# A change to a kernel

A Trainium2 kernel in raw Bass. Each change is traced through the code before it is run; then its result is given, and at the end why.

## The inputs

From the reference program:

~~~python
D_MODEL = 1024
BATCH = 1
SEQ = 256
DEPTH = 1
DEC_BATCH = 8
DEC_SEQ = 8
PAST_LEN = 2048
PAGE_SIZE = 128
HEAD_DIM = 64
N_Q_HEADS = 8
N_KV_HEADS = 2
GROUP = N_Q_HEADS // N_KV_HEADS
ATTN_WIDTH = N_Q_HEADS * HEAD_DIM
KV_WIDTH = N_KV_HEADS * HEAD_DIM
WINDOW = 128
ROPE_THETA = 500000.0
ROPE_DIM = HEAD_DIM // 4
CONV_WIDTH = D_MODEL - ATTN_WIDTH
CONV_K = 31
MIX_WIDTH = ATTN_WIDTH + CONV_WIDTH
IN_WIDTH = ATTN_WIDTH + 2 * KV_WIDTH + 2 * CONV_WIDTH
N_EXPERTS = 32
TOP_K = 4
D_FF = D_MODEL
SWIGLU_LIMIT = 7.0
SWIGLU_ALPHA = 1.702
MOE_BLOCK = 256
RMS_EPS = 1e-5
LN_EPS = 1e-5
kernel_name = "hymba_swa_sink_conformer_conv_moe_step"
_drawn_inputs = setup_inputs
def setup_inputs(seed: int = 0) -> dict:
    key = jax.random.key(seed)
    ks = jax.random.split(key, 24)
    f32 = jnp.float32
    nrm = lambda k, shape, s: jax.random.normal(k, shape, f32) * s
    return {
        "x_prompt": nrm(ks[0], (BATCH, SEQ, D_MODEL), 1.0),
        "x_sample": nrm(ks[1], (DEC_BATCH, DEC_SEQ, D_MODEL), 1.0),
        "cache_k": nrm(ks[2], (DEPTH, DEC_BATCH, WINDOW, N_KV_HEADS, HEAD_DIM), 1.0),
        "cache_v": nrm(ks[3], (DEPTH, DEC_BATCH, WINDOW, N_KV_HEADS, HEAD_DIM), 1.0),
        "state_conv": nrm(ks[4], (DEPTH, DEC_BATCH, CONV_K - 1, CONV_WIDTH), 0.5),
        "attn_norm_g": 1.0 + nrm(ks[5], (DEPTH, D_MODEL), 0.01),
        "w_in": nrm(ks[6], (DEPTH, D_MODEL, IN_WIDTH), D_MODEL ** -0.5),
        "attn_sinks": nrm(ks[7], (DEPTH, N_Q_HEADS), 0.5),
        "conv_w": nrm(ks[8], (DEPTH, CONV_K, CONV_WIDTH), CONV_K ** -0.5),
        "conv_b": nrm(ks[9], (DEPTH, CONV_WIDTH), 0.01),
        "conv_ln_g": 1.0 + nrm(ks[10], (DEPTH, CONV_WIDTH), 0.01),
        "conv_ln_b": nrm(ks[11], (DEPTH, CONV_WIDTH), 0.01),
        "w_out": nrm(ks[12], (DEPTH, MIX_WIDTH, D_MODEL), MIX_WIDTH ** -0.5),
        "ffn_norm_g": 1.0 + nrm(ks[13], (DEPTH, D_MODEL), 0.01),
        "router_w": nrm(ks[14], (DEPTH, D_MODEL, N_EXPERTS), D_MODEL ** -0.5),
        "router_b": nrm(ks[15], (DEPTH, N_EXPERTS), 0.01),
        "w1": nrm(ks[16], (DEPTH, N_EXPERTS, D_MODEL, 2 * D_FF), D_MODEL ** -0.5),
        "b1": nrm(ks[17], (DEPTH, N_EXPERTS, 2 * D_FF), 0.01),
        "w2": nrm(ks[18], (DEPTH, N_EXPERTS, D_FF, D_MODEL), D_FF ** -0.5),
        "b2": nrm(ks[19], (DEPTH, N_EXPERTS, D_MODEL), 0.01),
        "final_norm_g": 1.0 + nrm(ks[20], (D_MODEL,), 0.01),
    }
def setup_inputs(seed=0):
    import zlib
    import numpy as np
    out = dict(_drawn_inputs(seed))
    spreads = {}
    factors = {'attn_sinks': 8.0, 'b1': 8.0, 'b2': 8.0, 'final_norm_g': 5.882}
    for name, (base, spread) in spreads.items():
        noise = np.random.default_rng([zlib.crc32(name.encode()), seed]).standard_normal(out[name].shape)
        drawn = base * np.exp(spread * noise) if base else spread * noise
        out[name] = __import__('jax').numpy.asarray(drawn.astype(out[name].dtype))
    for name, factor in factors.items():
        out[name] = (out[name] * factor).astype(out[name].dtype)
    return out
~~~

## The kernel

This version passes the check below. Parts that the changes do not touch are left out, as marked.

~~~python
from contextlib import ExitStack
import concourse.bass as bass
from concourse import mybir
F32 = mybir.dt.float32
U32 = mybir.dt.uint32
I32 = mybir.dt.int32
ALU = mybir.AluOpType
ACT = mybir.ActivationFunctionType
AX = mybir.AxisListType
P = 128
D = 1024
KD = D // P
NT = 3
TOK = 320
TPAD = NT * P
PROMPT = 256
NB = 8
NS = 8
W = 128
HD = 64
G = 4
CW = 512
CJ = CW // P
TAPS = 31
CTX = TAPS - 1
E = 32
F = 1024
FT = F // P
SLOTS = 64
TOPK = 4
XB = 4
MAXB = 53
TRASH = 2 * TOK
EPS = 1e-5
LIMIT = 7.0
ALPHA = 1.702
C_ID, C_UP, C_ONE, C_ROT, C_IS = 0, 128, 256, 384, 512
C_IM = 640
C_IE = C_IM + MAXB
C_TK = C_IE + E
C_PAD = C_TK + NT
C_S1 = C_PAD + NT
C_S2 = C_S1 + 1
C_SG = C_S2 + 1
C_N = C_SG + G
A_COS, A_SIN = 0, TOK
A_CK = 2 * TOK
A_SK = A_CK + NT * 8
A_MP = A_SK + NT * 8
A_MS = A_MP + 2 * W
A_N = A_MS + 2 * 192
OUTS = 3 + 2 * (1 + NB) + 1 + NB
GROUPS = [(0, 4, 128, 0, 0), (1, 4, 128, 512, 1), (0, 4, 256, 1024, 2), (1, 4, 256, 2048, 4),
          (0, 2, 192, 3072, 6), (1, 2, 192, 3584, 7)]
def tables():
# ... lines 56 to 76 left out
    pos = np.concatenate([np.arange(PROMPT), np.tile(2048 + np.arange(NS), NB)]).astype(np.float32)
# ... lines 78 to 100 left out
def hybrid_step(nc, x_prompt, x_sample, cache_k, cache_v, state_conv, attn_norm_g, w_in, attn_sinks,
# ... lines 102 to 104 left out
    with ExitStack() as ctx:
        def sb(name, shape, dt=F32):
            return ctx.enter_context(nc.sbuf_tensor(name, shape, dt))
        def sem(name):
            return ctx.enter_context(nc.semaphore(name))
        def bc(ap, n):
            return ap.unsqueeze(len(ap.shape)).to_broadcast([*ap.shape, n])
        WA = sb("WA", [P, 16384])
        WB = sb("WB", [P, 16384])
# ... lines 114 to 138 left out
        SALL = c3
        C = sb("C", [P, C_N])
        ident = C[:, C_ID:C_ID + P]
        ones = C[:, C_ONE:C_ONE + P]
        X = sb("X", [P, NT, D])
        XT = sb("XT", [P, KD, TPAD])
        mixT = XT
        M1 = sb("M1", [P, 2752])
        A = M1[:, 0:A_N]
        kv = M1[:, 1344:2112].rearrange("p (i n) -> p i n", i=NT)
        sg = M1[:, 2112:2752].rearrange("p (j t) -> p j t", j=2)
        H = [M1[:, 0:1024], M1[:, 1024:2048]]
# ... lines 151 to 153 left out
        par = sb("par", [P, 28])
# ... lines 155 to 159 left out
        GT = M1[0:E, 2112:2112 + TPAD]
# ... lines 161 to 164 left out
        mx, nm, sd, rs, den = (small[:, 16 + 24 * n:40 + 24 * n].rearrange("p (g r) -> p g r", g=6) for n in range(5))
        cnt_i = sb("cnt_i", [1, 2 * E + 1], I32)
        gtab = sb("gtab", [SLOTS, MAXB], U32)
        stab = sb("stab", [P, MAXB], U32)
        wtab = sb("wtab", [P, MAXB])
        gcol = sb("gcol", [SLOTS, 1], U32)
        scol = sb("scol", [P, 1], U32)
        XTf = XT[:, :, :].rearrange("p k t -> p (k t)")
        Xf = X[:, :, :].rearrange("p i n -> p (i n)")
        lg = XTf[:, 0:96].rearrange("p (i e) -> p i e", i=NT)
        v8 = XTf[:, 96:120].rearrange("p (i k) -> p i k", i=NT)
# ... lines 176 to 178 left out
        gs = XTf[:, 144:147]
        mk = XTf[:, 148:160].rearrange("p (k i) -> p k i", k=TOPK)
        sk = XTf[:, 160:172].rearrange("p (k i) -> p k i", k=TOPK)
        oh = XTf[:, 192:576].rearrange("p (k i e) -> p k i e", k=TOPK, i=NT)
        tmp4 = XTf[:, 576:960].rearrange("p (k i e) -> p k i e", k=TOPK, i=NT)
        Mm = XTf[:, 960:1056].rearrange("p (i e) -> p i e", i=NT)
        Gg = XTf[:, 1056:1152].rearrange("p (i e) -> p i e", i=NT)
        rk = XTf[:, 1152:1248].rearrange("p (i e) -> p i e", i=NT)
        fl = XTf[:, 1248:1344].rearrange("p (i e) -> p i e", i=NT)
        bk = XTf[:, 1344:1440].rearrange("p (i e) -> p i e", i=NT)
        nb, inc, first, zero, cn = (XTf[:, 1440 + 32 * n:1472 + 32 * n] for n in range(5))
        ohm = XTf[:, 1600:1600 + 12 * MAXB].rearrange("p (k i m) -> p k i m", k=TOPK, i=NT)
        rhs = Xf[:, 0:24 * MAXB].rearrange("p (k i v m) -> p k i v m", k=TOPK, i=NT, v=2)
        ohs = Xf[:, 1280:2816].rearrange("p (k i s) -> p k i s", k=TOPK, i=NT)
        t1, inv, t2 = (XTf[:, 2300 + MAXB * n:2300 + MAXB * (n + 1)] for n in range(3))
        xg = Xf[0:SLOTS, 0:1024]
        xTe = Xf[:, 1024:1536]
        gate, lin = Xf[:, 1536:2048], Xf[:, 2048:2560]
        sig = Xf[:, 2560:3072]
        ysb = XTf[:, 0:512]
        swi = XTf[:, 512:1024]
        act_h = XTf[:, 1024:1536]
        hT = XTf[:, 1536:2048].rearrange("p (s h t) -> p s h t", s=4, h=2)
        sel = XTf[:, 2048:2304].rearrange("p (q s) -> p q s", q=4)
        fin = WA[:, 0:3072].rearrange("p (i n) -> p i n", i=NT)
        junk = WA[:, 3072:4096]
        gfin = WA[:, 4096:5120]
        b2_sb = WA[0:E, 5120:6144]
        PS = ctx.enter_context(nc.psum_tensor("PS", [P, 8, 512], F32))
        KVP = PS[:, 0:2, :].rearrange("p b n -> p (b n)")[:, 0:768].rearrange("p (i n) -> p i n", i=NT)
        consts_in, aconsts_in, x_in, rows_in = sem("consts_in"), sem("aconsts_in"), sem("x_in"), sem("rows_in")
        caches_in, late_in = sem("caches_in"), sem("late_in")
        ug_in = [sem("ug_in0"), sem("ug_in1")]
        kv_in, q_in, wout_in = sem("kv_in"), sem("q_in"), sem("wout_in")
        w1_in = [[sem(f"w1_in{u}{c}") for c in range(4)] for u in range(2)]
        w2_in = [sem("w2_in0"), sem("w2_in1")]
        tail_in = sem("tail_in")
        out_done, acc_init, y_out = sem("out_done"), sem("acc_init"), sem("y_out")
        h_out = [sem(f"h_out{i}") for i in range(NT)]
        names = ("pads early_tp par_ok st_ok pad_ok ssq_ok var_ok std_ok xn_ok xt_tp xt_v xt_a ug_done sg_ok a_ok "
                 "conv_ok kv_done kv_ok q_done q_ok rot_done rq_ok qT_ok krot_ok kT_tp kT_ok kc_tp kc_ok s_done s_evac nm_ok "
                 "exp_ok p_ok pt_done pt_ok o_done o_ok ln1 xc_ok sq_ok ln2 lnv_ok lns_ok z_ok mixc_ok "
                 "ct_tp ct_ok op_done x2_ok ssq2_ok var2_ok std2_ok h_ok h_tp hT_ok hT_used lg_done lgs_ok d_ok ge_ok m_ok g_ok rk_done an_ok "
                 "route_ok tab_done tab_ok gt_tp gt_ok vec act pool").split()
        S = {n: sem(n) for n in names}
        xg_ready, pool_step, xtp_ready, xT_ready = sem("xg_ready"), sem("pool_step"), sem("xtp_ready"), sem("xT_ready")
        gate_done, lin_done, g_ready, sig_ready = sem("gate_done"), sem("lin_done"), sem("g_ready"), sem("sig_ready")
        h_ready, htp_ready, hT_ready = sem("h_ready"), sem("htp_ready"), sem("hT_ready")
        yp_ready, y_ready, y_free, added = sem("yp_ready"), sem("y_ready"), sem("y_free"), sem("added")
        b1_in, vstep, turn, all_added, b2_in = (sem(n) for n in ("b1_in", "vstep", "turn", "all_added", "b2_in"))
        turned = sem("turned")
        fssq, fvar, fstd, b2_done, y_ok = sem("fssq"), sem("fvar"), sem("fstd"), sem("b2_done"), sem("y_ok")
        w1_v = w1.rearrange("l e (k p) n -> p (l e) k n", p=P)
        w2_v = w2.rearrange("l e (k p) n -> p (l e) k n", p=P)
        win_v = w_in[0].rearrange("(k p) n -> p k n", p=P)
        acc_t = acc_dram.rearrange("(i p h) n -> p i (h n)", p=P, h=2)
        nk_sv = nk_s[0].rearrange("b w h d -> b w (h d)")
        nv_sv = nv_s[0].rearrange("b w h d -> b w (h d)")
        def load_w1(eng, u, e, chunks=range(4)):
            for c in chunks:
                k0, n0 = 4 * (c % 2), F * (c // 2)
                src = w1_v[:, e, k0:k0 + 4, n0:n0 + F] if isinstance(e, int) else \
                    w1_v[:, bass.ds(e, 1), k0:k0 + 4, n0:n0 + F].rearrange("p o k n -> p (o k) n")
                eng.dma_start(w1buf[u][:, c], src).then_inc(w1_in[u][c], 16)
        def load_w2(eng, e):
            for c in range(2):
                src = w2_v[:, e, 4 * c:4 * c + 4, :] if isinstance(e, int) else \
                    w2_v[:, bass.ds(e, 1), 4 * c:4 * c + 4, :].rearrange("p o k n -> p (o k) n")
                eng.dma_start(w2buf[:, 4 * c:4 * c + 4, :], src).then_inc(w2_in[c], 16)
        def Hs(i):
            return H[i % 2]
        PT_ORDER = [(0, 0), (1, 0), (2, 0), (2, 1), (3, 0), (3, 1), (4, 0), (5, 0)]
        PT_BANK = [0, 1, 2, 3, 4, 3, 6, 7]
        PT_N = len(PT_ORDER)
        def pt_moves(n):
            g, kb = PT_ORDER[n]
            o, b = GROUPS[g][3], PT_BANK[n]
            if g < 4:
                return [(SALL[:, o + 512 * kb:o + 512 * kb + 512], PS[:, b, :])]
            return [(SALL[:, o:o + 256], PS[:, b, 0:256]), (SALL[0:64, o + 256:o + 512], PS[0:64, b, 256:512])]
        OB = [(1, 3), (4, 5), (0, 2)]
        BB = [(0, 1), (2, 4), (5, 6)]
        block = ctx.enter_context(nc.Block())
        @block.sync
        def _(sp):
            sp.dma_start(X[:, 0:2, :], x_prompt[0].rearrange("(i p) n -> p i n", p=P)).then_inc(x_in, 16)
            sp.dma_start(X[0:64, 2, :], x_sample.rearrange("b t n -> (b t) n")).then_inc(x_in, 16)
            for n in range(2):
                for o in (768, 1280):
                    o += 256 * n
                    sp.dma_start(win[:, :, o:o + 256], win_v[:, :, o:o + 256]).then_inc(ug_in[n], 16)
            sp.dma_start(win[:, :, 512:768], win_v[:, :, 512:768]).then_inc(kv_in, 16)
            sp.dma_start(win[:, :, 0:512], win_v[:, :, 0:512]).then_inc(q_in, 16)
            load_w1(sp, 0, 0, range(2))
            sp.wait_ge(S["q_done"], 4)
            load_w1(sp, 1, 1, range(3))
            sp.wait_ge(S["conv_ok"], CJ)
            sp.wait_ge(S["ct_tp"], 2)
            for h in range(2):
                sp.dma_start(wout[64 * h:64 * h + 64, 0:G, :],
                             w_out[0, 256 * h:256 * h + 256, :].rearrange("(g d) n -> d g n", g=G)).then_inc(wout_in, 16)
            sp.dma_start(wout[:, G:KD, :], w_out[0, 512:1024, :].rearrange("(j p) n -> p j n", p=P)).then_inc(wout_in, 16)
            sp.wait_ge(S["o_done"], 6)
            sp.wait_ge(S["mixc_ok"], CJ)
            load_w1(sp, 0, 0, range(2, 4))
            load_w1(sp, 1, 1, range(3, 4))
            sp.wait_ge(S["op_done"], NT)
            load_w2(sp, 0)
            sp.wait_ge(S["tab_ok"], 6)
            with sp.Fori(0, E // 2 - 1) as i:
                for u in range(2):
                    end = sp.value_load(cnt_i[0:1, bass.ds(2 * i + (E + u + 1), 1)], min_val=1, max_val=MAXB - 1)
                    sp.wait_ge(lin_done, end)
                    load_w1(sp, u, 2 * i + u + 2)
                    sp.wait_ge(yp_ready, end)
                    load_w2(sp, 2 * i + u + 1)
            end = sp.value_load(cnt_i[0:1, 2 * E - 1:2 * E], min_val=1, max_val=MAXB - 1)
            sp.wait_ge(lin_done, end)
            sp.wait_ge(yp_ready, end)
            load_w2(sp, E - 1)
            sp.dma_start(gfin, final_norm_g.partition_broadcast(P)).then_inc(tail_in, 16)
            sp.dma_start(b2_sb, b2[0]).then_inc(b2_in, 16)
            sp.wait_ge(all_added, 1)
            sp.dma_start(fin, acc_t).then_inc(tail_in, 16)
            for i in range(NT):
                sp.wait_ge(y_ok, i + 1)
                if i < 2:
                    sp.dma_start(y_prompt[0, P * i:P * i + P, :], fin[:, i, :]).then_inc(y_out, 16)
                else:
                    sp.dma_start(y_sample.rearrange("b t n -> (b t) n"), fin[0:64, i, :]).then_inc(y_out, 16)
            sp.wait_ge(y_out, 16 * NT)
        @block.scalar
        def _(act):
            step = [0]
            def own(ins):
                step[0] += 1
                ins.then_inc(S["act"], 1)
                act.wait_ge(S["act"], step[0])
# ... lines 317 to 342 left out
            act.wait_ge(S["early_tp"], 1)
            act.copy(par[:, :], PS[:, 7, 0:28]).then_inc(S["par_ok"], 1)
            act.copy(cwT[:, :, :], PS[:, 7, 32:32 + CJ * TAPS].rearrange("p (j t) -> p j t", j=CJ)).then_inc(S["par_ok"], 1)
            for j in range(CJ):
# ... lines 347 to 350 left out
            for k in range(1, KD, 2):
                act.wait_ge(S["xt_tp"], k + 1)
                act.activation(XT[:, k, :], PS[:, k, 0:TPAD], ACT.Copy, scale=par[:, k:k + 1]).then_inc(S["xt_a"], 1)
            for j in range(CJ):
                act.wait_ge(S["ug_done"], j + 1)
# ... lines 356 to 384 left out
            for j in range(CJ):
                act.wait_ge(S["z_ok"], j + 1)
                act.activation(mixT[:, G + j, 0:TOK], yc[:, j, :], ACT.Silu, scale=par[:, 20 + j:21 + j],
                               bias=par[:, 24 + j:25 + j]).then_inc(S["mixc_ok"], 1)
            for n in range(PT_N):
                act.wait_ge(S["pt_done"], n + 2 if n in (2, 4) else n + 1)
# ... lines 391 to 394 left out
                act.wait_ge(S["x2_ok"], 2 * i + 2)
                act.activation(junk2, X[:, i, :], ACT.Square, accum_out=ssq[:, i:i + 1]).then_inc(S["ssq2_ok"], 1)
                act.wait_ge(S["var2_ok"], i + 1)
                act.activation(std[:, i:i + 1], var[:, i:i + 1], ACT.Sqrt).then_inc(S["std2_ok"], 1)
            act.wait_ge(S["d_ok"], 1)
            act.activation(ge, ge, ACT.Exp).then_inc(S["ge_ok"], 1)
            act.wait_ge(S["gt_tp"], 1)
            act.copy(GT[:, :], PS[0:E, 5, 0:TPAD]).then_inc(S["gt_ok"], 1)
            act.wait_ge(S["tab_ok"], 6)
            total = act.value_load(cnt_i[0:1, 2 * E:2 * E + 1], min_val=E, max_val=MAXB - 1)
            with act.Fori(0, total) as m:
                act.wait_ge(g_ready, m + 1)
                act.activation(sig, gate, ACT.Sigmoid, scale=ALPHA).then_inc(sig_ready, 1)
                for c in range(2):
                    act.wait_ge(htp_ready, 2 * m + c + 1)
                    act.copy(hT[:, 2 * c:2 * c + 2], PS[:, 4 + c, 0:256].rearrange("p (s h t) -> p s h t", s=2, h=2))\
                        .then_inc(hT_ready, 1)
                act.wait_ge(y_free, m + 1)
                act.wait_ge(yp_ready, m + 1)
                act.activation(ysb, PS[:, 3, :], ACT.Copy, scale=wtab[:, bass.ds(m, 1)]).then_inc(y_ready, 1)
            for i in range(NT):
                act.wait_ge(fssq, 2 * i + 2)
# ... lines 417 to 420 left out
        def _(pe):
            mm = nc.tensor.matmul
            tp = nc.tensor.transpose
            def router(i):
                pe.wait_ge(S["h_ok"], i + 1)
                if i == 1:
                    pe.wait_ge(S["x2_ok"], 2)
                pair = [6, 7]
                if i:
                    pe.wait_ge(S["hT_ok"], i)
                for k in range(KD):
                    last = nc.tensor.transpose(PS[:, pair[k // 4], P * (k % 4):P * (k % 4) + P], Hs(i)[:, P * k:P * k + P], ident)
                last.then_inc(S["h_tp"], 1)
                pe.wait_ge(S["hT_ok"], i + 1)
                if i == 0:
                    pe.wait_ge(late_in, 32)
                    pe.wait_ge(S["x2_ok"], 2)
                for k in range(KD):
                    last = nc.tensor.matmul(PS[:, 1, E * i:E * i + E], hTr[:, k, :], rw[:, k, :], start=(k == 0), stop=(k == KD - 1))
                last.then_inc(S["lg_done"], 1)
            pe.wait_ge(consts_in, 16)
            pe.wait_ge(rows_in, 16 * 7)
            tp(PS[:, 7, 0:28], par_rows, ident[0:28, 0:28])
            for j in range(CJ):
                tp(PS[:, 7, 32 + TAPS * j:32 + TAPS * (j + 1)], cw_rows[:, P * j:P * j + P], ident[0:TAPS, 0:TAPS])
            for j in range(CJ):
                for q in range(2):
                    o = 256 * (j % 2) + 120 * q
                    last = tp(PS[:, 5 + j // 2, o:o + 120], st_rows[:, q, P * j:P * j + P], ident[0:120, 0:120])
            last.then_inc(S["early_tp"], 1)
            pe.wait_ge(S["xn_ok"], NT)
            for k in range(KD):
                if k == 4:
                    pe.wait_ge(S["st_ok"], CJ)
                    pe.wait_ge(S["par_ok"], 2)
                for i in range(NT):
                    last = tp(PS[:, k, P * i:P * i + P], xn[:, i, P * k:P * k + P], ident)
                last.then_inc(S["xt_tp"], 1)
            pe.wait_ge(S["xt_v"], KD // 2)
            pe.wait_ge(S["xt_a"], KD // 2)
            for j in range(CJ):
                if j % 2 == 0:
                    pe.wait_ge(ug_in[j // 2], 32)
                for n, o in enumerate((768, 1280)):
                    for k in range(KD):
                        last = mm(PS[:, 2 * j + n, 0:TOK], win[:, k, o + P * j:o + P * j + P], XT[:, k, 0:TOK],
                                  start=(k == 0), stop=(k == KD - 1))
# ... lines 468 to 534 left out
            for j in range(CJ):
                pe.wait_ge(S["sq_ok"], j + 1)
                mm(PS[:, 5, 0:TOK], ones, sg[:, j % 2, :], start=(j == 0), stop=(j == CJ - 1)).then_inc(S["ln2"], 1)
            def turn_p(n):
                g, kb = PT_ORDER[n]
                _, R, K, o, _ = GROUPS[g]
# ... lines 541 to 552 left out
                last.then_inc(S["pt_done"], 1)
            def values(n, bank, first_kb, last_kb):
                g, kb = PT_ORDER[n]
                h, o = GROUPS[g][0], GROUPS[g][3]
                hp = slice(64 * h, 64 * h + 64)
                pe.wait_ge(S["pt_ok"], n + 1)
                return mm(PS[hp, bank, :], kv[:, kb, P + 64 * h:P + 64 * h + 64], SALL[:, o + 512 * kb:o + 512 * kb + 512],
                          start=first_kb, stop=last_kb)
# ... lines 561 to 592 left out
            for i in range(NT):
                for n in range(2):
                    for k in range(KD):
                        last = mm(PS[:, OB[i][n], :], mixT[:, k, P * i:P * i + P], wout[:, k, 512 * n:512 * n + 512],
                                  start=(k == 0), stop=(k == KD - 1))
                last.then_inc(S["op_done"], 1)
                if i >= 1:
# ... lines 600 to 610 left out
            for i in range(NT):
                last = tp(PS[0:E, 5, P * i:P * i + P], Gg[:, i, :], ident)
            last.then_inc(S["gt_tp"], 1)
            pe.wait_ge(S["route_ok"], 1)
            for n in range(TOPK * NT):
                k, i = n // NT, n % NT
                last = mm(PS[:, 1, 0:2 * MAXB], ohs[:, k, i, :], rhs[:, k, i, :, :].rearrange("p v m -> p (v m)"),
                          start=(n == 0), stop=(n == TOPK * NT - 1))
            last.then_inc(S["tab_done"], 1)
            pe.wait_ge(S["tab_ok"], 6)
            pe.wait_ge(b1_in, 16)
            with pe.Fori(0, E // 2) as i:
                for u in range(2):
                    nblk = pe.value_load(cnt_i[0:1, bass.ds(2 * i + u, 1)], min_val=1, max_val=XB + 1)
                    at = pe.value_load(cnt_i[0:1, bass.ds(E + 2 * i + u, 1)], min_val=0, max_val=MAXB - 2)
                    with pe.Fori(0, nblk) as b:
                        m = at + b
                        pe.wait_ge(xg_ready, 16 * m + 16)
                        pe.sem_inc(turned, 1)
                        for k in range(KD):
                            last = tp(PS[:, 0, SLOTS * k:SLOTS * k + SLOTS], xg[:, P * k:P * k + P], ident[0:SLOTS, 0:SLOTS])
                        last.then_inc(xtp_ready, 1)
                        pe.wait_ge(xT_ready, m + 1)
                        for s, done in ((0, gate_done), (1, lin_done)):
                            for n in range(2):
                                mm(PS[64 * n:64 * n + 64, 1 + s, :], sel[:, 2 * s + n, :], b1q[:, :], start=True, stop=False)
                            for k in range(KD):
                                c = 2 * s + k // 4
                                if k % 4 == 0:
                                    pe.wait_ge(w1_in[u][c], 16 * i + 16)
                                for n in range(2):
                                    last = mm(PS[64 * n:64 * n + 64, 1 + s, :], xTe[:, SLOTS * k:SLOTS * k + SLOTS],
                                              w1buf[u][:, c, k % 4, 512 * n:512 * n + 512], start=False, stop=(k == KD - 1))
                            last.then_inc(done, 1)
                        for c in range(2):
                            pe.wait_ge(h_ready, 2 * m + c + 1)
                            for s in range(2):
                                o = P * (2 * c + s)
                                last = tp(PS[:, 4 + c, P * s:P * s + P], act_h[:, o:o + P], ident)
                            last.then_inc(htp_ready, 1)
                        for c in range(2):
                            pe.wait_ge(w2_in[c], 16 * (2 * i + u) + 16)
                        for s in range(4):
                            if s % 2 == 0:
                                pe.wait_ge(hT_ready, 2 * m + s // 2 + 1)
                            for h in range(2):
                                for n in range(2):
                                    last = mm(PS[64 * n:64 * n + 64, 3, :], hT[:, s, h, :], w2buf[:, 4 * h + s, 512 * n:512 * n + 512],
                                              start=(s == 0 and h == 0), stop=(s == 3 and h == 1))
                        last.then_inc(yp_ready, 1)
            pe.wait_ge(S["gt_ok"], 1)
            pe.wait_ge(b2_in, 16)
# ... lines 663 to 667 left out
        def _(dve):
            v = nc.vector
            step = [0]
            def own(ins):
                step[0] += 1
                ins.then_inc(S["vec"], 1)
                dve.wait_ge(S["vec"], step[0])
# ... lines 675 to 684 left out
            for k in range(0, KD, 2):
                dve.wait_ge(S["xt_tp"], k + 1)
                v.tensor_scalar(XT[:, k, :], PS[:, k, 0:TPAD], par[:, k:k + 1], None, ALU.mult).then_inc(S["xt_v"], 1)
            dve.wait_ge(caches_in, 16 * 3)
            for n in range(4):
# ... lines 690 to 697 left out
            ys = yc[:, :, PROMPT:TOK].rearrange("p j (b t) -> p j b t", b=NB)
            def gated(j):
                dve.wait_ge(S["sg_ok"], j + 1)
                v.tensor_tensor(aP[:, j, CTX:CTX + PROMPT], PS[:, 2 * j, 0:PROMPT], sg[:, j % 2, 0:PROMPT], ALU.mult)
                v.tensor_tensor(aS[:, j, :, CTX:CTX + NS], PS[:, 2 * j, PROMPT:TOK].rearrange("p (b t) -> p b t", b=NB),
                                sg[:, j % 2, PROMPT:TOK].rearrange("p (b t) -> p b t", b=NB), ALU.mult).then_inc(S["a_ok"], 1)
# ... lines 704 to 759 left out
            for g, (h, R, K, o, bank) in enumerate(GROUPS):
# ... lines 761 to 763 left out
                own(v.reciprocal(den[:, g, 0:R], den[:, g, 0:R]))
                v.tensor_tensor(s, s, bc(den[:, g, 0:R], K), ALU.mult).then_inc(S["p_ok"], 1)
            for n, bank in enumerate((0, 2)):
                dve.wait_ge(S["o_done"], 2 * n + 2)
# ... lines 768 to 773 left out
            dve.wait_ge(out_done, 16 * OUTS)
            def finish_rows(i):
                for n in range(2):
                    v.tensor_tensor(X[:, i, 512 * n:512 * n + 512], PS[:, OB[i][n], :], X[:, i, 512 * n:512 * n + 512], ALU.add)\
                        .then_inc(S["x2_ok"], 1)
                dve.wait_ge(S["ssq2_ok"], i + 1)
                v.tensor_scalar(var[:, i:i + 1], ssq[:, i:i + 1], 1.0 / D, EPS, ALU.mult, ALU.add).then_inc(S["var2_ok"], 1)
                dve.wait_ge(S["std2_ok"], i + 1)
                own(v.reciprocal(rstd[:, i:i + 1], std[:, i:i + 1]))
                if i == 2:
                    dve.wait_ge(h_out[0], 16)
                    dve.wait_ge(S["h_tp"], 1)
                v.tensor_scalar(Hs(i), X[:, i, :], rstd[:, i:i + 1], None, ALU.mult).then_inc(S["h_ok"], 1)
            def turn_rows(i):
                dve.wait_ge(S["h_tp"], i + 1)
                if i:
                    dve.wait_ge(S["lg_done"], i)
                v.tensor_tensor(hTr[:, :, :], PS[:, 6:8, :].rearrange("p b (k t) -> p (b k) t", k=4), bc(par[:, 8:16], P), ALU.mult)\
                    .then_inc(S["hT_ok"], 1)
# ... lines 793 to 805 left out
            step[0] += 1
            v.tensor_tensor(ge, v8[:, :, 0:TOPK], v8[:, :, 0:1].to_broadcast([P, NT, TOPK]), ALU.subtract).then_inc(S["d_ok"], 1)
            dve.wait_ge(S["vec"], step[0])
            own(v.tensor_copy(idf, i8[:, :, 0:TOPK]))
# ... lines 810 to 833 left out
            for b in range(2, XB + 1):
                v.scalar_tensor_tensor(fl, rk, float(SLOTS * b), fl, ALU.is_ge, ALU.add).then_inc(S["vec"], 1)
                v.scalar_tensor_tensor(nb, cn, float(SLOTS * b), nb, ALU.is_gt, ALU.add).then_inc(S["vec"], 1)
                step[0] += 2
                dve.wait_ge(S["vec"], step[0])
            own(v.tensor_tensor_scan(inc, nb, zero, 0.0, ALU.add, ALU.add))
            own(v.tensor_tensor(first, inc, nb, ALU.subtract))
            v.tensor_copy(cnt_i[0:1, 0:E], nb[0:1, :]).then_inc(S["tab_ok"], 1)
            v.tensor_copy(cnt_i[0:1, E:2 * E], first[0:1, :]).then_inc(S["tab_ok"], 1)
            v.tensor_copy(cnt_i[0:1, 2 * E:2 * E + 1], inc[0:1, E - 1:E]).then_inc(S["tab_ok"], 1)
            v.tensor_tensor(bk, fl, first.unsqueeze(1).to_broadcast([P, NT, E]), ALU.add)
            own(v.scalar_tensor_tensor(rk, fl, -float(SLOTS), rk, ALU.mult, ALU.add))
# ... lines 846 to 848 left out
            own(v.tensor_reduce(mk, tmp4[:, :, :, :], AX.X, ALU.add))
            for k in range(TOPK):
                last = v.tensor_tensor(tmp4[:, k], oh[:, k], rk, ALU.mult)
            own(last)
            v.tensor_reduce(sk, tmp4[:, :, :, :], AX.X, ALU.add)
            own(v.tensor_tensor(mk, mk, C[:, C_PAD:C_PAD + NT].unsqueeze(1).to_broadcast([P, TOPK, NT]), ALU.add))
            dve.wait_ge(acc_init, 16 * NT)
            for k in range(TOPK):
                v.tensor_tensor(ohm[:, k], C[:, C_IM:C_IM + MAXB].unsqueeze(1).to_broadcast([P, NT, MAXB]), bc(mk[:, k, :], MAXB),
                                ALU.is_equal)
                last = v.tensor_tensor(ohs[:, k], C[:, C_IS:C_IS + P].unsqueeze(1).to_broadcast([P, NT, P]), bc(sk[:, k, :], P),
                                       ALU.is_equal)
            own(last)
            for k in range(TOPK):
                v.tensor_tensor(rhs[:, k, :, 0, :], ohm[:, k], bc(C[:, C_TK:C_TK + NT], MAXB), ALU.mult)
                last = v.tensor_tensor(rhs[:, k, :, 1, :], ohm[:, k], bc(ge[:, :, k], MAXB), ALU.mult)
            last.then_inc(S["route_ok"], 1)
            dve.wait_ge(S["tab_done"], 1)
            v.tensor_copy(wtab[:, :], PS[:, 1, MAXB:2 * MAXB]).then_inc(S["tab_ok"], 1)
            own(v.tensor_copy(t1, PS[:, 1, 0:MAXB]))
            v.tensor_scalar(inv, t1, 0.0, C[:, C_S1:C_S1 + 1], ALU.is_equal, ALU.mult)
            v.tensor_scalar(gtab[:, :], t1[0:SLOTS], -1.0, 0.0, ALU.add, ALU.max).then_inc(S["tab_ok"], 1)
            own(v.tensor_scalar(t2, t1, 2.0, C[:, C_S2:C_S2 + 1], ALU.mult, ALU.add))
            v.tensor_tensor(stab[:, :], t2, inv, ALU.add).then_inc(S["tab_ok"], 1)
            dve.wait_ge(S["tab_ok"], 6)
            with dve.Fori(0, E) as e:
                nblk = dve.value_load(cnt_i[0:1, bass.ds(e, 1)], min_val=1, max_val=XB + 1)
                at = dve.value_load(cnt_i[0:1, bass.ds(E + e, 1)], min_val=0, max_val=MAXB - 2)
                with dve.Fori(0, nblk) as b:
                    m = at + b
                    v.tensor_copy(sel, bc(C[:, bass.ds(4 * e + C_ID, 4)], SLOTS))
                    dve.wait_ge(xtp_ready, m + 1)
                    v.tensor_tensor(xTe.rearrange("p (k s) -> p k s", k=KD), PS[:, 0, :].rearrange("p (k s) -> p k s", k=KD),
                                    bc(par[:, 8:16], SLOTS), ALU.mult).then_inc(xT_ready, 1)
                    dve.wait_ge(gate_done, m + 1)
                    v.tensor_scalar(gate, PS[:, 1, :], LIMIT, None, ALU.min).then_inc(g_ready, 1)
                    dve.wait_ge(sig_ready, m + 1)
                    v.tensor_tensor(swi, gate, sig, ALU.mult).then_inc(vstep, 1)
                    dve.wait_ge(lin_done, m + 1)
                    for c in range(2):
                        o = slice(256 * c, 256 * c + 256)
                        v.tensor_scalar(lin[:, o], PS[:, 2, o], LIMIT, -LIMIT, ALU.min, ALU.max).then_inc(vstep, 1)
                    for c in range(2):
                        o = slice(256 * c, 256 * c + 256)
                        dve.wait_ge(vstep, 3 * m + c + 2)
                        v.scalar_tensor_tensor(act_h[:, o], lin[:, o], 1.0, swi[:, o], ALU.add, ALU.mult).then_inc(h_ready, 1)
            dve.wait_ge(tail_in, 32)
            for i in range(NT):
                dve.wait_ge(b2_done, i + 1)
                for n in range(2):
                    f = fin[:, i, 512 * n:512 * n + 512]
                    v.tensor_tensor(f, PS[:, BB[i][n], :], f, ALU.add).then_inc(fssq, 1)
                dve.wait_ge(fvar, 2 * i + 1)
                v.tensor_scalar(var[:, i:i + 1], ssq[:, i:i + 1], 1.0 / D, EPS, ALU.mult, ALU.add).then_inc(fvar, 1)
                dve.wait_ge(fstd, i + 1)
                own(v.reciprocal(rstd[:, i:i + 1], std[:, i:i + 1]))
                v.scalar_tensor_tensor(fin[:, i, :], fin[:, i, :], rstd[:, i:i + 1], gfin, ALU.mult, ALU.mult).then_inc(y_ok, 1)
        @block.gpsimd
        def _(pool):
# ... lines 908 to 944 left out
            pool.wait_ge(out_done, 16 * OUTS)
            pool.sem_inc(turn, 1)
            for i in range(NT):
                pool.wait_ge(S["x2_ok"], 2 * i + 2)
                pool.dma_start(acc_t[:, i, :], X[:, i, :]).then_inc(acc_init, 16)
                pool.wait_ge(S["h_ok"], i + 1)
                pool.dma_start(h_dram[P * i:P * i + P, :], Hs(i)).then_inc(h_out[i], 16)
            pool.wait_ge(S["tab_ok"], 6)
            for i in range(NT):
                pool.wait_ge(h_out[i], 16)
            pool.wait_ge(acc_init, 16 * NT)
            total = pool.value_load(cnt_i[0:1, 2 * E:2 * E + 1], min_val=E, max_val=MAXB - 1)
            hmax = pool.to_reg(TPAD - 1)
            amax = pool.to_reg(2 * TPAD - 1)
            def gather(m):
                g.indirect_dma_start(out=xg, out_offset=None, in_=h_dram[:, :],
                                     in_offset=bass.IndirectOffsetOnAxis(ap=gcol[:, 0:1], axis=0),
                                     bounds_check=hmax, oob_is_err=True).then_inc(xg_ready, 16)
            pool.sem_inc(y_free, 1)
            g.tensor_copy(gcol[:, :], gtab[:, 0:1]).then_inc(turn, 1)
            pool.wait_ge(turn, 2)
            gather(0)
            with pool.Fori(0, total) as m:
                pool.wait_ge(xg_ready, 16 * m + 16)
                pool.wait_ge(xtp_ready, m + 1)
                pool.sem_inc(turn, 1)
                g.tensor_copy(gcol[:, :], gtab[:, bass.ds(m + 1, 1)]).then_inc(turn, 1)
                g.tensor_copy(scol[:, :], stab[:, bass.ds(m, 1)]).then_inc(turn, 1)
                pool.wait_ge(turn, 3 * m + 5)
                pool.sem_inc(pool_step, 1)
                gather(m + 1)
                pool.wait_ge(y_ready, m + 1)
                pool.sem_inc(pool_step, 1)
                g.indirect_dma_start(out=acc_dram[:, :], out_offset=bass.IndirectOffsetOnAxis(ap=scol[:, 0:1], axis=0),
                                     in_=ysb, in_offset=None, bounds_check=amax, oob_is_err=True,
                                     compute_op=ALU.add).then_inc(added, 16)
                pool.wait_ge(added, 16 * m + 16)
                pool.sem_inc(y_free, 1)
            pool.wait_ge(xg_ready, 16 * total + 16)
            pool.sem_inc(all_added, 1)
_INS = ["x_prompt", "x_sample", "cache_k", "cache_v", "state_conv", "attn_norm_g", "w_in", "attn_sinks",
        "conv_w", "conv_b", "conv_ln_g", "conv_ln_b", "w_out", "ffn_norm_g", "router_w", "router_b",
        "w1", "b1", "w2", "b2", "final_norm_g"]
_OUTS = [(1, PROMPT, D), (NB, NS, D), (1, 1, W, 2, HD), (1, 1, W, 2, HD), (1, 1, CTX, CW),
         (1, NB, W, 2, HD), (1, NB, W, 2, HD), (1, NB, CTX, CW)]
def kernel(**inputs):
    import numpy as _np
    import concourse.bacc as _bacc
# ... lines 993 to 997 left out
    for name, a in [*((n, inputs[n]) for n in _INS), ("consts", consts), ("aconsts", aconsts)]:
        a = _np.ascontiguousarray(a)
        arrays[f"in_{name}_dram"] = a
        args.append(nc.dram_tensor(f"in_{name}_dram", a.shape, _mybir.dt.from_np(a.dtype), kind="ExternalInput").ap())
    for i, shape in enumerate(_OUTS):
        args.append(nc.dram_tensor(f"out_{i}_dram", shape, F32, kind="ExternalOutput").ap())
    args.append(nc.dram_tensor("h_rows", (TPAD, D), F32, kind="Internal").ap())
    args.append(nc.dram_tensor("acc_rows", (2 * TPAD, D // 2), F32, kind="Internal").ap())
# ... lines 1006 to 1009 left out
~~~

## The check

Each version is built for the chip and then run in the instruction-level simulator with its race detector on. The run must end, and the outputs must be finite and agree with the reference within bounds. A version can fail by a data race, a semaphore race, a deadlock, NaN or inf, wrong values, a read of memory that it has not written, or a refusal by the build. The simulator fills memory that was never written with NaN and refuses most reads of bytes that still belong to an earlier tile.

## Change 1, to the kernel above

~~~diff
--- before.py
+++ after.py
@@ -29,7 +29,7 @@
 SLOTS = 64
 TOPK = 4
 XB = 4
-MAXB = 53
+MAXB = 54
 TRASH = 2 * TOK
 EPS = 1e-5
 LIMIT = 7.0
@@ -189,7 +189,7 @@
         nb, inc, first, zero, cn = (XTf[:, 1440 + 32 * n:1472 + 32 * n] for n in range(5))
         ohm = XTf[:, 1600:1600 + 12 * MAXB].rearrange("p (k i m) -> p k i m", k=TOPK, i=NT)
         rhs = Xf[:, 0:24 * MAXB].rearrange("p (k i v m) -> p k i v m", k=TOPK, i=NT, v=2)
-        ohs = Xf[:, 1280:2816].rearrange("p (k i s) -> p k i s", k=TOPK, i=NT)
+        ohs = Xf[:, 1296:2832].rearrange("p (k i s) -> p k i s", k=TOPK, i=NT)
         t1, inv, t2 = (XTf[:, 2300 + MAXB * n:2300 + MAXB * (n + 1)] for n in range(3))
         xg = Xf[0:SLOTS, 0:1024]
         xTe = Xf[:, 1024:1536]
@@ -224,7 +224,7 @@
         xg_ready, pool_step, xtp_ready, xT_ready = sem("xg_ready"), sem("pool_step"), sem("xtp_ready"), sem("xT_ready")
         gate_done, lin_done, g_ready, sig_ready = sem("gate_done"), sem("lin_done"), sem("g_ready"), sem("sig_ready")
         h_ready, htp_ready, hT_ready = sem("h_ready"), sem("htp_ready"), sem("hT_ready")
-        yp_ready, y_ready, y_free, added = sem("yp_ready"), sem("y_ready"), sem("y_free"), sem("added")
+        sel_ready, yp_ready, y_ready, y_free, added = sem("sel_ready"), sem("yp_ready"), sem("y_ready"), sem("y_free"), sem("added")
         b1_in, vstep, turn, all_added, b2_in = (sem(n) for n in ("b1_in", "vstep", "turn", "all_added", "b2_in"))
         turned = sem("turned")
         fssq, fvar, fstd, b2_done, y_ok = sem("fssq"), sem("fvar"), sem("fstd"), sem("b2_done"), sem("y_ok")
@@ -257,7 +257,7 @@
                 return [(SALL[:, o + 512 * kb:o + 512 * kb + 512], PS[:, b, :])]
             return [(SALL[:, o:o + 256], PS[:, b, 0:256]), (SALL[0:64, o + 256:o + 512], PS[0:64, b, 256:512])]
         OB = [(1, 3), (4, 5), (0, 2)]
-        BB = [(0, 1), (2, 4), (5, 6)]
+        BB = [(1, 2), (4, 5), (6, 7)]
         block = ctx.enter_context(nc.Block())
         @block.sync
         def _(sp):
@@ -287,12 +287,12 @@
             sp.wait_ge(S["tab_ok"], 6)
             with sp.Fori(0, E // 2 - 1) as i:
                 for u in range(2):
-                    end = sp.value_load(cnt_i[0:1, bass.ds(2 * i + (E + u + 1), 1)], min_val=1, max_val=MAXB - 1)
+                    end = sp.value_load(cnt_i[0:1, bass.ds(2 * i + (E + u + 1), 1)], min_val=1, max_val=MAXB - 2)
                     sp.wait_ge(lin_done, end)
                     load_w1(sp, u, 2 * i + u + 2)
                     sp.wait_ge(yp_ready, end)
                     load_w2(sp, 2 * i + u + 1)
-            end = sp.value_load(cnt_i[0:1, 2 * E - 1:2 * E], min_val=1, max_val=MAXB - 1)
+            end = sp.value_load(cnt_i[0:1, 2 * E - 1:2 * E], min_val=1, max_val=MAXB - 2)
             sp.wait_ge(lin_done, end)
             sp.wait_ge(yp_ready, end)
             load_w2(sp, E - 1)
@@ -401,7 +401,7 @@
             act.wait_ge(S["gt_tp"], 1)
             act.copy(GT[:, :], PS[0:E, 5, 0:TPAD]).then_inc(S["gt_ok"], 1)
             act.wait_ge(S["tab_ok"], 6)
-            total = act.value_load(cnt_i[0:1, 2 * E:2 * E + 1], min_val=E, max_val=MAXB - 1)
+            total = act.value_load(cnt_i[0:1, 2 * E:2 * E + 1], min_val=E, max_val=MAXB - 2)
             with act.Fori(0, total) as m:
                 act.wait_ge(g_ready, m + 1)
                 act.activation(sig, gate, ACT.Sigmoid, scale=ALPHA).then_inc(sig_ready, 1)
@@ -438,6 +438,10 @@
                 for k in range(KD):
                     last = nc.tensor.matmul(PS[:, 1, E * i:E * i + E], hTr[:, k, :], rw[:, k, :], start=(k == 0), stop=(k == KD - 1))
                 last.then_inc(S["lg_done"], 1)
+            def turn_x():
+                for k in range(KD):
+                    last = tp(PS[:, 0, SLOTS * k:SLOTS * k + SLOTS], xg[:, P * k:P * k + P], ident[0:SLOTS, 0:SLOTS])
+                last.then_inc(xtp_ready, 1)
             pe.wait_ge(consts_in, 16)
             pe.wait_ge(rows_in, 16 * 7)
             tp(PS[:, 7, 0:28], par_rows, ident[0:28, 0:28])
@@ -619,18 +623,19 @@
             last.then_inc(S["tab_done"], 1)
             pe.wait_ge(S["tab_ok"], 6)
             pe.wait_ge(b1_in, 16)
+            pe.wait_ge(xg_ready, 16)
+            turn_x()
             with pe.Fori(0, E // 2) as i:
                 for u in range(2):
                     nblk = pe.value_load(cnt_i[0:1, bass.ds(2 * i + u, 1)], min_val=1, max_val=XB + 1)
-                    at = pe.value_load(cnt_i[0:1, bass.ds(E + 2 * i + u, 1)], min_val=0, max_val=MAXB - 2)
+                    at = pe.value_load(cnt_i[0:1, bass.ds(E + 2 * i + u, 1)], min_val=0, max_val=MAXB - 3)
                     with pe.Fori(0, nblk) as b:
                         m = at + b
-                        pe.wait_ge(xg_ready, 16 * m + 16)
+                        pe.wait_ge(xT_ready, m + 1)
+                        pe.wait_ge(xg_ready, 16 * m + 32)
                         pe.sem_inc(turned, 1)
-                        for k in range(KD):
-                            last = tp(PS[:, 0, SLOTS * k:SLOTS * k + SLOTS], xg[:, P * k:P * k + P], ident[0:SLOTS, 0:SLOTS])
-                        last.then_inc(xtp_ready, 1)
-                        pe.wait_ge(xT_ready, m + 1)
+                        turn_x()
+                        pe.wait_ge(sel_ready, m + 1)
                         for s, done in ((0, gate_done), (1, lin_done)):
                             for n in range(2):
                                 mm(PS[64 * n:64 * n + 64, 1 + s, :], sel[:, 2 * s + n, :], b1q[:, :], start=True, stop=False)
@@ -871,15 +876,17 @@
             own(v.tensor_scalar(t2, t1, 2.0, C[:, C_S2:C_S2 + 1], ALU.mult, ALU.add))
             v.tensor_tensor(stab[:, :], t2, inv, ALU.add).then_inc(S["tab_ok"], 1)
             dve.wait_ge(S["tab_ok"], 6)
+            def gain_x():
+                v.tensor_tensor(xTe.rearrange("p (k s) -> p k s", k=KD), PS[:, 0, :].rearrange("p (k s) -> p k s", k=KD),
+                                bc(par[:, 8:16], SLOTS), ALU.mult).then_inc(xT_ready, 1)
+            dve.wait_ge(xtp_ready, 1)
+            gain_x()
             with dve.Fori(0, E) as e:
                 nblk = dve.value_load(cnt_i[0:1, bass.ds(e, 1)], min_val=1, max_val=XB + 1)
-                at = dve.value_load(cnt_i[0:1, bass.ds(E + e, 1)], min_val=0, max_val=MAXB - 2)
+                at = dve.value_load(cnt_i[0:1, bass.ds(E + e, 1)], min_val=0, max_val=MAXB - 3)
                 with dve.Fori(0, nblk) as b:
                     m = at + b
-                    v.tensor_copy(sel, bc(C[:, bass.ds(4 * e + C_ID, 4)], SLOTS))
-                    dve.wait_ge(xtp_ready, m + 1)
-                    v.tensor_tensor(xTe.rearrange("p (k s) -> p k s", k=KD), PS[:, 0, :].rearrange("p (k s) -> p k s", k=KD),
-                                    bc(par[:, 8:16], SLOTS), ALU.mult).then_inc(xT_ready, 1)
+                    v.tensor_copy(sel, bc(C[:, bass.ds(4 * e + C_ID, 4)], SLOTS)).then_inc(sel_ready, 1)
                     dve.wait_ge(gate_done, m + 1)
                     v.tensor_scalar(gate, PS[:, 1, :], LIMIT, None, ALU.min).then_inc(g_ready, 1)
                     dve.wait_ge(sig_ready, m + 1)
@@ -892,6 +899,8 @@
                         o = slice(256 * c, 256 * c + 256)
                         dve.wait_ge(vstep, 3 * m + c + 2)
                         v.scalar_tensor_tensor(act_h[:, o], lin[:, o], 1.0, swi[:, o], ALU.add, ALU.mult).then_inc(h_ready, 1)
+                    dve.wait_ge(xtp_ready, m + 2)
+                    gain_x()
             dve.wait_ge(tail_in, 32)
             for i in range(NT):
                 dve.wait_ge(b2_done, i + 1)
@@ -953,7 +962,7 @@
             for i in range(NT):
                 pool.wait_ge(h_out[i], 16)
             pool.wait_ge(acc_init, 16 * NT)
-            total = pool.value_load(cnt_i[0:1, 2 * E:2 * E + 1], min_val=E, max_val=MAXB - 1)
+            total = pool.value_load(cnt_i[0:1, 2 * E:2 * E + 1], min_val=E, max_val=MAXB - 2)
             hmax = pool.to_reg(TPAD - 1)
             amax = pool.to_reg(2 * TPAD - 1)
             def gather(m):
@@ -961,18 +970,23 @@
                                      in_offset=bass.IndirectOffsetOnAxis(ap=gcol[:, 0:1], axis=0),
                                      bounds_check=hmax, oob_is_err=True).then_inc(xg_ready, 16)
             pool.sem_inc(y_free, 1)
-            g.tensor_copy(gcol[:, :], gtab[:, 0:1]).then_inc(turn, 1)
-            pool.wait_ge(turn, 2)
-            gather(0)
+            for m in range(2):
+                if m:
+                    pool.wait_ge(xg_ready, 16)
+                    pool.wait_ge(xtp_ready, 1)
+                g.tensor_copy(gcol[:, :], gtab[:, m:m + 1]).then_inc(turn, 1)
+                pool.wait_ge(turn, m + 2)
+                gather(m)
             with pool.Fori(0, total) as m:
-                pool.wait_ge(xg_ready, 16 * m + 16)
-                pool.wait_ge(xtp_ready, m + 1)
+                pool.wait_ge(xg_ready, 16 * m + 32)
+                pool.wait_ge(xtp_ready, m + 2)
                 pool.sem_inc(turn, 1)
-                g.tensor_copy(gcol[:, :], gtab[:, bass.ds(m + 1, 1)]).then_inc(turn, 1)
-                g.tensor_copy(scol[:, :], stab[:, bass.ds(m, 1)]).then_inc(turn, 1)
+                g.tensor_copy(gcol[:, :], gtab[:, bass.ds(m + 2, 1)]).then_inc(turn, 1)
                 pool.wait_ge(turn, 3 * m + 5)
                 pool.sem_inc(pool_step, 1)
-                gather(m + 1)
+                gather(m + 2)
+                g.tensor_copy(scol[:, :], stab[:, bass.ds(m, 1)]).then_inc(turn, 1)
+                pool.wait_ge(turn, 3 * m + 6)
                 pool.wait_ge(y_ready, m + 1)
                 pool.sem_inc(pool_step, 1)
                 g.indirect_dma_start(out=acc_dram[:, :], out_offset=bass.IndirectOffsetOnAxis(ap=scol[:, 0:1], axis=0),
@@ -980,7 +994,7 @@
                                      compute_op=ALU.add).then_inc(added, 16)
                 pool.wait_ge(added, 16 * m + 16)
                 pool.sem_inc(y_free, 1)
-            pool.wait_ge(xg_ready, 16 * total + 16)
+            pool.wait_ge(xg_ready, 16 * total + 32)
             pool.sem_inc(all_added, 1)
 _INS = ["x_prompt", "x_sample", "cache_k", "cache_v", "state_conv", "attn_norm_g", "w_in", "attn_sinks",
         "conv_w", "conv_b", "conv_ln_g", "conv_ln_b", "w_out", "ffn_norm_g", "router_w", "router_b",
~~~

### Trace

1. The hunks, in order.
   - `MAXB` goes from 53 to 54. This shifts `C_IE` and every later column of `C`, and widens `gtab`, `stab`, `wtab`, `ohm`, `rhs`, `t1`, `inv` and `t2`.
   - `ohs` moves to `Xf[:, 1296:2832]`.
   - A new semaphore `sel_ready` appears.
   - `BB` becomes `[(1, 2), (4, 5), (6, 7)]`.
   - `max_val` bounds become `MAXB - 2` and `MAXB - 3`.
   - PE: a helper `turn_x` is called once before the loop for block 0; trip m then turns block m+1 into bank 0.
   - DVE: `gain_x` is called once before the loop, and then at the end of trip m for block m+1. `sel` now increments `sel_ready`.
   - Pool: two gathers come before the loop, trip m gathers m+2, the `scol` copy moves behind the gather, and the last wait is `16 * total + 32`.

2. Layout with 54.
   - `rhs` is 24·54 = 1296 columns and ends exactly where `ohs` begins. `ohs` ends at 2832, inside the 3072 of `Xf`.
   - `ohm` is 648 columns, 1600 to 2248, below `t1` at 2300. `t2` ends at 2462, below 3072.
   - The table matmul writes 108 columns of bank 1, and `wtab` reads 54:108.
   - SBUF grows by four words per partition, plus any padding.
   - The contents of `tables` are left out. The printed column names of `C` from `C_IE` on derive from `MAXB`.

3. Bounds: can m+2 leave `gtab`? `total` is at most 54−2 = 52, so m is at most 51 and `bass.ds(m + 2, 1)` at most 53, the last column. Real counts fit too: 1280 assignments in blocks of 64 over 32 experts, each with at least one block, stay at or below 52. The other bounds keep their old numbers, 52 and 51.

4. What do the two surplus gathers read? Columns `total` and `total+1` match no `mk`, so `t1` is 0 there. `gtab` then takes max(0−1, 0) = 0, a written row of `h_dram` and inside `hmax`. The data is finite.

5. `turn` by hand.
   - Before: `pool.sem_inc(turn, 1)` gives 1.
   - Prologue m=0: the copy gives 2, wait 2. Prologue m=1: the copy gives 3, wait 3.
   - Trip 0: `sem_inc` 4, `gcol` copy 5, wait 3·0+5 = 5; `scol` copy 6, wait 6.
   - Trip 1: 7, 8 with wait 8, then 9 with wait 9. Trip 51: starts at 156, then 157, 158 with wait 158, 159 with wait 159.
   
   Each wait needs every increment issued so far, so no other increment can stand in.

6. `gcol` and `scol` reuse. Trip m rewrites `gcol` after `xg_ready` 16m+32, which means gathers 0 to m+1 have all landed. Only one gather is in flight at a time, so partial counts of two DMAs cannot mix, the hazard the Trainium skill describes under why a DMA increments by 16. `scol` is rewritten after the preceding trip's `pool.wait_ge(added, 16 * m + 16)`. The scatter follows the wait on 3m+6, so it sees the new `scol`.

7. `xg` reuse. Gather m+2 overwrites `xg` after `xtp_ready` m+2. The prologue turn gives 1 and trip m's turn gives m+2, so block m+1 has been read. In the prologue gather 1 waits for `xtp_ready` 1. PE trip m reads after `xg_ready` 16m+32, so gather m+1 is complete, and gather m+2 cannot start before that turn completes. Gather 0 overwrites `rhs` columns only after `tab_ok` 6, whose last increments follow `tab_done`.

8. Bank 0. Turn 0 writes it and `gain_x` 0 reads it after `xtp_ready` 1. PE trip 0 waits `xT_ready` 1 before turn 1. DVE reads turn 1 after `xtp_ready` 2, and PE trip 1 waits `xT_ready` 2. The same alternation holds at trip 25 (27 turns, 26 gains required first) and at the last. No read and write of bank 0 overlap.

9. `xTe`: does the early turn damage the operand of block m? The turn goes to PSUM, and `xTe` changes only in `gain_x`. Trip m's matmuls follow `xT_ready` m+1, so block m is present. `gain_x` for m+1 stands behind `dve.wait_ge(lin_done, m + 1)`, and the gate and lin matmuls have finished reading by then.

10. `sel`. Previously `xT_ready` followed the `sel` copy and covered it; now it precedes the copy. `pe.wait_ge(sel_ready, m + 1)` takes that role before the first `sel` matmul. The rewrite for block m+1 follows `lin_done` m+1 on DVE, behind all four `sel` reads. The first `sel` overlaps `t1` at columns 2300:2304, but the readers of `t1` precede `stab`, whose completion is in `tab_ok` 6.

11. Banks 1 and 2 across trips. PE overwrites them in trip m after `sel_ready` m+1, which is later on DVE than all reads of block m−1; PE also waited for both `h_ready` increments of that block. `act_h`, `hT`, bank 3, banks 4/5 and `ysb` keep their waits. The transposes of `act_h` precede the next `gate_done` in PE order, and the Trainium skill's tensor-engine page has matmuls complete in program order.

12. Can the chain stick? PE trip m needs gather m+1, issued in pool trip m−1 before that trip's `y_ready` wait. That pool trip needs `xtp_ready` m+1, given in PE trip m−1, and the scatter of block m−2, which PE has already produced. DVE's final wait in trip m, `xtp_ready` m+2, is met at the start of PE trip m. Trip 0 needs gather 1, which needs only turn 0. No cycle.

13. The end, with total T. PE's last trip waits `xg_ready` 16T+16, from gather T, issued in pool trip T−2; T is at least 32. It raises `xtp_ready` to T+1, which pool's last trip and DVE's last trip both need. Pool then issues gather T+1, and T+2 gathers make 16T+32, the final wait. Nothing remains in flight.

14. The tail and `BB`. DVE's last `gain_x` may still read bank 0 while PE begins the `b2` matmuls. The new `BB` leaves bank 0 out. Banks 1 and 2 were last read before the last `h_ready`, which PE waited for. Banks 4 and 5 were copied before the last `hT_ready`, also waited for. Banks 6 and 7 were last read by DVE before `hT_ok`. Bank 3, still read for `ysb`, is absent as before. PE's tail matmul lines are left out; DVE reads through `BB`, and the pairs are disjoint.

15. Legality. `gain_x` has one PSUM input and writes SBUF, and the helpers only move existing instructions. The printed semaphores number about 130, below the 256 on the core, of which some are reserved. The PE prologue has no `turned` increment, but its `wait_ge` stands directly before the transposes and orders them.

16. Weighing. No fault was found. The riskiest new accesses are the `sel` read, closed by `pe.wait_ge(sel_ready, m + 1)`, and the surplus `gain_x` beside the tail, closed by the new `BB`. The remaining risk lies in the omitted table and tail lines. The forecast is a pass.

Verdict before the run: it passes the check (chance of passing: 90 in 100).

### Result

The version passed the check.

## Why change 1 passed

A near version failed with a data race:

~~~text
PsumBankConflict: PSUM bank conflict (core 0): PE WRITE(PS) and the earlier DVE READ(PS) both use PSUM bank 0, partitions 0-31, and nothing orders them: the earlier instruction is DVE instruction #697 and engine PE is only synchronized with DVE instructions through #696.
Prior Instruction I-2114 : DVE TensorTensor wait:S[xtp_ready]>=R[DVE_tmp_2111] out=[dt.float32@X_set+1024:[[3072, 128], [1, 512]]] in=[dt.float32@PS_set:[[4096, 128], [1, 512]], dt.float32@par_set+8:[[28, 128], [1, 8], [0, 64]]] op=AluOpType.mult  update:S[xT_ready]++1
[cut]
~~~

From that version to this one:

~~~diff
--- before.py
+++ after.py
@@ -258,5 +258,5 @@
             return [(SALL[:, o:o + 256], PS[:, b, 0:256]), (SALL[0:64, o + 256:o + 512], PS[0:64, b, 256:512])]
         OB = [(1, 3), (4, 5), (0, 2)]
-        BB = [(0, 1), (2, 4), (5, 6)]
+        BB = [(1, 2), (4, 5), (6, 7)]
         block = ctx.enter_context(nc.Block())
         @block.sync
~~~

The most fragile place is the hand-over from the expert loop to the `b2` tail. `gain_x` now closes each DVE trip. The last one reads `PS[:, 0, :]` for a block past the end and raises `xT_ready` to total+1. The last PE wait on that semaphore, in trip total−1, asks only for total, so nothing orders this read before the tail matmuls. `BB = [(1, 2), (4, 5), (6, 7)]` keeps them off bank 0.

The near version kept `BB = [(0, 1), (2, 4), (5, 6)]`. Its message names a PE write of bank 0 against the `DVE TensorTensor` that waits on `xtp_ready`, multiplies by `par_set+8` and updates `xT_ready`, which is `gain_x`. PE was synchronized one DVE instruction short of it. In the kernel before the change, every such read was followed by PE's `pe.wait_ge(xT_ready, m + 1)` in the same trip, so bank 0 was free at the tail.

The replacement banks are quiet: the last `h_ready` covers 1 and 2, the last `hT_ready` covers 4 and 5, and 6 and 7 were last used before the loop.

The rule is the PSUM page's: two engines must not use one bank and quadrant at once. The message applies it.

On a chip. No chip run of this version is shown, and a pass in the simulator leaves that open.

The trace in hindsight. The forecast was right. Step 14 decided it: it found that the last `gain_x` may still read bank 0 while PE starts the tail, and closed this with the new `BB`; the near version's message confirms that race. 

Recounted: `rhs` ends at 1296, `ohs` at 2832, `turn` reaches 159 in trip 51, and total+2 gathers give `16 * total + 32`. Step 14 rested partly on the left-out PE tail lines and inferred their banks from `BB` as DVE reads it. Step 2 left the contents of `tables` open. The pass settles both doubts for the simulator.

To carry over. When a loop is pipelined so that its last trip does one surplus PSUM read, compare the final wait of the other engine with the final increment, then check which banks the code after the loop writes.
